# A change to a kernel

A Trainium2 kernel in raw Bass. Each change is traced through the code before it is run; then its result is given, and at the end why.

## The inputs

From the reference program:

~~~python
D_MODEL = 1024
BATCH = 1
SEQ = 1024
DEPTH = 2
DEC_BATCH = 1
DEC_SEQ = 64
PAST_LEN = 128
CHUNK = 64
PLE_DIM = 256
ALPHA = (2 * DEPTH) ** 0.25
BETA = (8 * DEPTH) ** -0.25
NORM_EPS = 1e-5
A_WIDTH = D_MODEL // 2
A_BLOCKS = 8
A_BLOCK_DIM = A_WIDTH // A_BLOCKS
A_CONV = 4
A_C = 8.0
B_HEADS = 4
B_HEAD_DIM = 128
B_WIDTH = B_HEADS * B_HEAD_DIM
B_CONV = 4
C_HEAD_DIM = 64
C_WIDTH = D_MODEL // 2
C_HEADS = C_WIDTH // C_HEAD_DIM
C_DECAY_LORA = 64
C_AAA_LORA = 64
C_GATE_LORA = 128
C_LNX_EPS = 64e-5
C_PROJ = 3 * C_WIDTH + C_DECAY_LORA + C_AAA_LORA + C_GATE_LORA
D_HEADS = 4
D_Q_LORA = 384
D_KV_LORA = 256
D_NOPE = 128
D_ROPE = 64
D_V = 128
D_WIDTH = D_HEADS * D_V
D_PROJ = D_Q_LORA + D_KV_LORA + D_ROPE
MLA_SCALE = (D_NOPE + D_ROPE) ** -0.5
ROPE_THETA = 10000.0
Q_BLOCK = 128
D_FF = 2816
FFN_CONV = 3
IN0 = 2 * A_WIDTH + 4 * B_WIDTH + 2 * B_HEADS
IN1 = C_PROJ + D_PROJ
kernel_name = 'hybrid_streaming_encoder_step'
~~~

The reference program's inputs, by name, type and shape:

~~~text
x_prompt: float32 [1, 1024, 1024]
x_sample: float32 [1, 64, 1024]
state_a_conv: float32 [1, 3, 512]
state_a_h: float32 [1, 512]
state_b_conv: float32 [1, 3, 1536]
state_b_s: float32 [1, 4, 128, 128]
state_c_shift: float32 [1, 1, 1792]
state_c_s: float32 [1, 8, 64, 64]
cache_d_ckv: float32 [1, 128, 256]
cache_d_krope: float32 [1, 128, 64]
state_ffn_conv: float32 [2, 1, 2, 5632]
p_prompt: float32 [2, 1, 1024, 256]
p_sample: float32 [2, 1, 64, 256]
w_in0: float32 [1024, 3080]
a_conv_w: float32 [4, 512]
a_conv_b: float32 [512]
a_w_r: float32 [8, 64, 64]
a_b_r: float32 [512]
a_w_i: float32 [8, 64, 64]
a_b_i: float32 [512]
a_lambda: float32 [512]
b_conv_w: float32 [4, 1536]
b_a_log: float32 [4]
b_dt_bias: float32 [4]
b_norm_g: float32 [128]
w_out0: float32 [1024, 1024]
w_in1: float32 [1024, 2496]
c_mu: float32 [1792]
c_w0: float32 [512]
c_w2: float32 [64, 512]
c_a0: float32 [512]
c_a2: float32 [64, 512]
c_g2: float32 [128, 512]
c_k_k: float32 [512]
c_k_a: float32 [512]
c_r_k: float32 [8, 64]
c_lnx_g: float32 [512]
c_lnx_b: float32 [512]
d_qa_g: float32 [384]
d_w_qb: float32 [384, 768]
d_kva_g: float32 [256]
d_w_kvb: float32 [256, 1024]
w_out1: float32 [1024, 1024]
ln_mix_g: float32 [2, 1024]
ln_mix_b: float32 [2, 1024]
ffn_w_up: float32 [2, 1024, 5632]
ffn_conv_w: float32 [2, 3, 5632]
ffn_conv_b: float32 [2, 5632]
ffn_w_down: float32 [2, 2816, 1024]
ln_ffn_g: float32 [2, 1024]
ln_ffn_b: float32 [2, 1024]
ple_w_gate: float32 [2, 1024, 1024]
ple_b_gate: float32 [2, 1024]
ple_w_proj: float32 [2, 256, 1024]
~~~

## The kernel

This version passes the check below. Parts that the changes do not touch are left out, as marked.

~~~python
def _np():
    import numpy as np
    return np
def column_plan():
    names = [("a_conv_w0", 4), ("a_conv_w1", 4), ("a_conv_w2", 4), ("a_conv_w3", 4)]
    plan, at = {}, 0
    for name, n in [("conv0_w0", 16), ("conv0_w1", 16), ("conv0_w2", 16), ("conv0_w3", 16), ("conv0_b", 16),
                    ("a_b_r", 4), ("a_b_i", 4), ("a_lambda", 4), ("b_norm_g", 1), ("c_mu", 14), ("c_w0", 4), ("c_a0", 4),
                    ("c_k_k", 4), ("c_k_a", 4), ("c_r_k", 4), ("c_lnx_g", 4), ("c_lnx_b", 4), ("d_qa_g", 3), ("d_kva_g", 2)]:
        plan[name] = at
        at += n
    for layer in range(2):
# ... lines 13 to 18 left out
    plan, at = {}, 0
# ... lines 20 to 27 left out
    plan, at = {}, 0
# ... lines 29 to 32 left out
S0, P0, NT = 4, 72, 1096
def lay_out(inp):
    np = _np()
# ... lines 36 to 50 left out
    def full(w):
        for m in range(w.shape[1] // 128):
            units.append(unit(w[:, m * 128:(m + 1) * 128]))
# ... lines 54 to 65 left out
        downs(10)
    def ple(layer):
# ... lines 68 to 74 stand in the diff
    w1 = a["w_in1"]
    full(w1[:, :1792])
    full(w1[:, 1792:2432])
    full(np.concatenate([w1[:, 2432:2496], w1[:, 2432:2496]], 1))
# ... lines 79 to 91 left out
    def col(v):
        return np.asarray(v).reshape(-1, 128).T
# ... lines 94 to 114 left out
    small = np.zeros((128, nsmall), f32)
# ... lines 116 to 126 left out
    swap = np.zeros((128, 128), f32)
    swap[(t // 64) * 64 + (t % 64 + 32) % 64, t] = 1
    sput("half_swap", swap)
    sput("pair_upper", (t[:, None] % 64 <= np.arange(64)[None, :]).astype(f32))
# ... lines 131 to 141 stand in the diff
    sput("hist_conv0", hist.reshape(3, 16, 128).transpose(2, 1, 0))
    sput("h0", a["state_a_h"].reshape(4, 128).T)
# ... lines 144 to 146 left out
    pos = np.zeros(NT, f32)
# ... lines 148 to 167 left out
def gather(r):
    np = _np()
    op, _ = out_plan()
    def rows(v, at, n):
        return np.ascontiguousarray(v[:, :, at:at + n].transpose(2, 1, 0).reshape(1, n, -1))
    def kept(name, tiles, each):
        return r["kept"][:, op[name]:op[name] + tiles * each].reshape(128, tiles, each)
# ... lines 175 to 178 left out
    for at in (3, 0):
        out.append(rows(conv[:, 0:4], at, 3))
    for at in (1, 0):
        out.append(rows(h, at, 1)[0])
    for at in (3, 0):
# ... lines 184 to 186 left out
    for at in (1, 0):
# ... lines 188 to 193 left out
    for at in (2, 0):
        out.append(np.stack([rows(f[:, i * 44:(i + 1) * 44], at, 2) for i in range(2)]))
    return tuple(out)
def build(nc, io, NU):
# ... lines 198 to 202 left out
    ds = bass.ds
    NB, BW = 4, NT // 4
    TILE = NT * 4
    cp, NCOL = column_plan()
    sp_, NSMALL = small_plan()
# ... lines 208 to 212 left out
    with ctx:
        def sb(name, shape, dt=F32):
            return ctx.enter_context(nc.sbuf_tensor(name, shape, dt))
        def sem(name):
            return ctx.enter_context(nc.semaphore(name))
        RAW = sb("RAW", [128, 2, 1024])
        WHI = sb("WHI", [128, 2, 1024], F32R)
        WLO = sb("WLO", [128, 2, 1024], F32R)
# ... lines 221 to 227 stand in the diff
        LAM = sb("LAM", [128, 16])
        KOC = [sb("KOC%d" % p, [128, 4]) for p in range(2)]
        base = -(-nc.sbuf_base // 32) * 32
        SLAB = (nc.sbuf_usable_end - base) // 32 * 32
        PS = ctx.enter_context(nc.psum_tensor("PS", [128, 8, 512], F32))
        def at(name, shape, offset, dt=F32):
            assert offset % 32 == 0
            n = 4
            for x in shape[1:]:
                n *= x
            assert offset + n <= SLAB, (name, offset + n, SLAB)
            return nc.alloc_sbuf_tensor_at(name, shape, dt, offset=base + offset)
        XH = at("XH", [128, 8, NT], 0, F32R)
        XL = at("XL", [128, 8, NT], 8 * TILE, F32R)
        AR = 16 * TILE
# ... lines 243 to 250 stand in the diff
                [4 * TILE + n * SET for n in range(8)] + [12 * TILE + n * SET for n in range(6)]]
        def pair(name, n):
            return [at("%s%d" % (name, p), [128, 4, 128], SETS[p][n]) for p in range(2)]
        KT, QT, VT, DA, DB, EG, LM = [pair(x, n) for n, x in enumerate(("KT", "QT", "VT", "DA", "DB", "EG", "LM"))]
        TA, TT, WW, VB, KO, RR, VN = [pair(x, 7 + n) for n, x in enumerate(("TA", "TT", "WW", "VB", "KO", "RR", "VN"))]
        SP, SS = at("SP", [128, 4, 128], AR + 16 * TILE + 14 * SET), at("SS", [128, 4, 128], AR + 16 * TILE + 15 * SET)
        RN = [at("RN%d" % n, [128, NT], AR + (18 + n) * TILE) for n in range(4)]
# ... lines 258 to 323 left out
        def small(name, n, first=0):
            return SMALL[:, sp_[name] + first:sp_[name] + first + n]
        IDENT, ONES, UPPER = small("identity", 128), small("ones", 128), small("upper", 128)
        def col(name, j=0):
            return COL[:, cp[name] + j:cp[name] + j + 1]
        def col_at(name, j):
            return COL[:, ds(cp[name] + j, 1)]
        BETA = BETA36[:, :].rearrange("p (c h) -> p c h", h=4)
        PSBA = PS[:, 7, 0:72].rearrange("p (c j) -> p c j", j=8)
        def col4(name):
            return COL[:, cp[name]:cp[name] + 4]
        GATE = nc.dram_tensor("gate_rows", [4, 128, NT], F32).ap()
# ... lines 336 to 339 left out
        ZROW = nc.dram_tensor("z_rows", [4, 128, NT], F32).ap()
        params_in, x_in = sem("params_in"), sem("x_in")
        raw_in = [sem("raw_in0"), sem("raw_in1")]
        hi_split, unit_split = sem("hi_split"), sem("unit_split")
        unit_done, part_done = sem("unit_done"), sem("part_done")
        slot_act, slot_dve = sem("slot_act"), sem("slot_dve")
        xh_ready, xl_ready = sem("xh_ready"), sem("xl_ready")
        row_out = [sem("row_out0"), sem("row_out1")]
        conv_done = sem("conv_done")
        dve_step, act_step = sem("dve_step"), sem("act_step")
        ba_done, ba_copied = sem("ba_done"), sem("ba_copied")
        eps_set = sem("eps_set")
        ba_split, g_ready, ba_act, ba_vec = sem("ba_split"), sem("g_ready"), sem("ba_act"), sem("ba_vec")
        rg_done, rg_read, rg_vec, rg_act = sem("rg_done"), sem("rg_read"), sem("rg_vec"), sem("rg_act")
        silu_done, lam_vec, lam_act, gate_in = sem("silu_done"), sem("lam_vec"), sem("lam_act"), sem("gate_in")
# ... lines 355 to 360 stand in the diff
        gdn_act = [sem("gdn_act%d" % p) for p in range(2)]
# ... lines 362 to 387 left out
            "c_ready", "lora_in", "c_state_in", "c_state_set", "c_state_out")]
# ... lines 389 to 394 stand in the diff
        def down_unit(l, g):
            return OUT_UNIT[l] + 8 + 6 * g + 8
        class Stages:
            def __init__(self, *names):
                self.index = {n: k + 1 for k, n in enumerate(names)}
                self.count = len(names)
            def at(self, i, name):
                return i * self.count + self.index[name] + 1
# ... lines 403 to 412 left out
        class Steps:
# ... lines 414 to 421 left out
            def enter(self, i, per, first=0):
                self.n -= first * per
                self.i, self.per, self.start = i, per, self.n
            def leave(self, count):
                assert self.n - self.start == self.per, (self.n - self.start, self.per)
                self.n, self.i = self.start + self.per * count, None
        def banks(slot, width=BW):
            return PS[:, 4 * slot:4 * slot + 4, 0:width]
        def rows(x, width=BW):
            return x.rearrange("p (b n) -> p b n", n=width)
# ... lines 432 to 440 left out
            def at(self, j, name):
                return j[0] * self.count + (self.index[name] + self.count * j[1])
# ... lines 443 to 468 left out
        def is_first(j, p):
            return isinstance(j[0], int) and j == (0, 0) and p == 0
# ... lines 471 to 527 left out
        def matmul_unit(slot, ring, first, nk, hi, lo, width=BW):
            for b in range(NB):
                n, last = 0, None
                for k in range(nk):
                    w = slice(first + k * 128, first + (k + 1) * 128)
                    for wt, r in ((WHI, hi), (WHI, lo), (WLO, hi)):
                        last = nc.tensor.matmul(PS[:, 4 * slot + b, 0:width], wt[:, ring, w],
                                                r[:, k, b * width:(b + 1) * width],
                                                start=n == 0, stop=n == 3 * nk - 1)
                        n += 1
            return last
        @block.sync
        def _(sp):
# ... lines 541 to 595 left out
            sp.dma_start(io["kept"], KEPT[:, :]).then_inc(outs_done, 16)
            sp.wait_ge(outs_done, 16)
        @block.gpsimd
        def _(pool):
# ... lines 600 to 606 stand in the diff
                        pool.wait_ge(raw_in[s], 16 * i + 16)
                        pool.wait_ge(unit_done, 2 * i + s + 1)
                        nc.gpsimd.tensor_tensor(WHI[:, s, :], RAW[:, s, :], ZERO.to_broadcast([128, 1024]), ALU.add)\
                            .then_inc(hi_split, 1)
                        pool.wait_ge(hi_split, 2 * i + s + 1)
                        nc.gpsimd.tensor_tensor(WLO[:, s, :], RAW[:, s, :], WHI[:, s, :], ALU.subtract)\
                          .then_inc(unit_split, 1)
            def norm_low(n):
                for k in range(8):
                    pool.wait_ge(ln_hi, 2 * k + 2 + 16 * n)
                    nc.gpsimd.tensor_tensor(XL[:, k, :], Y[:, k, :], XH[:, k, :], ALU.subtract).then_inc(ln_lo, 1)
            def layer_end(l, last):
                first = OUT_UNIT[l]
                norm_low(2 * l)
                split_units((first + 10) // 2, (first + 76) // 2)
# ... lines 622 to 627 stand in the diff
                    nc.gpsimd.tensor_tensor(LM[p][:, :, :], DB[p][:, :, :], heads_of(level_mask(l)), ALU.mult).then_inc(s, 1)
# ... lines 629 to 631 left out
                elif name == "blocks":
# ... lines 633 to 635 left out
                    nc.gpsimd.tensor_tensor(QT[p][:, :, :], QT[p][:, :, :], EG[p][:, :, :], ALU.mult).then_inc(s, 1)
# ... lines 637 to 642 stand in the diff
            def c_step(name, j, p):
# ... lines 644 to 646 left out
                for h in range(2):
                    last = nc.gpsimd.tensor_tensor(A_B[p][half(h), :, half(h)], ARI[p][half(h), :, 0:64], zeros(h), ALU.add)
# ... lines 649 to 659 left out
            layer_end(1, NU // 2)
# ... lines 661 to 674 stand in the diff
                for k in range(8):
                    for x, w in ((XH, WBAH), (XL, WBAH), (XH, WBAL)):
                        last = nc.tensor.matmul(PS[:, 7, 8 * c:8 * c + 8], x[:, k, t0:t0 + 128],
# ... lines 678 to 704 stand in the diff
                    last = nc.tensor.matmul(PS[:, bank, 128 * h:128 * h + 128], lhs[:, h, :], rhs[:, h, :],
# ... lines 706 to 781 left out
            def up(l, g, unit):
                for t in range(4):
                    pe.wait_ge(unit_split, unit + t + 1)
                    matmul_unit(t % 2, t % 2, 0, 8, XH, XL).then_inc(unit_done, 1)
            def down(l, g, unit, slots=True):
                pe.wait_ge(h_done, g + 2 + 12 * l)
                for m in range(8):
                    if m % 4 == 0:
                        pe.wait_ge(unit_split, unit + m // 4 + 1)
# ... lines 791 to 795 left out
                    last.then_inc(part_done if m % 4 < 3 else unit_done, 1)
# ... lines 797 to 802 stand in the diff
                        pe.wait_ge(out_read, 2 * i + s + 1 + 10 * l)
                        matmul_unit(s, s, 0, 8, XH, XL).then_inc(unit_done, 1)
# ... lines 805 to 807 left out
                for t in range(4):
                    pe.wait_ge(unit_split, first + 8 + t + 1)
                    if t >= 2:
                        pe.wait_ge(up_read, t + 45 * l)
                    matmul_unit(t % 2, t % 2, 0, 8, XH, XL).then_inc(unit_done, 1)
                with pe.Fori(1, 11) as g:
                    for t in range(4):
                        pe.wait_ge(unit_split, 6 * g + first + 6 + t + 1)
                        pe.wait_ge(up_read, 4 * g + t + 45 * l)
                        pe.wait_ge(down_read, 8 * g - 7 + min(t, 1) + 90 * l)
                        matmul_unit(t % 2, t % 2, 0, 8, XH, XL).then_inc(unit_done, 1)
# ... lines 819 to 881 left out
            for j in range(10):
                t0 = P0 + 128 * j if j < 8 else (NT if j == 8 else S0)
# ... lines 884 to 892 left out
            def scores(i, hh, n):
                t0, nq = queries(n)
# ... lines 895 to 906 left out
            def weigh(i, hh, n):
                t0, nq = queries(n)
# ... lines 909 to 1021 left out
            for m in range(5):
# ... lines 1023 to 1028 left out
                if m:
# ... lines 1030 to 1032 left out
                    for n in range(NB):
                        last = nc.tensor.matmul(PS[:, 4 + n, 0:BW], PAIR_ONES, SQC[(m - 1) % 2][:, n * BW:(n + 1) * BW],
                                                start=True, stop=True)
                    last.then_inc(f_var, 1)
            layer_end(1)
# ... lines 1038 to 1132 stand in the diff
                t0 = tile_columns(j, p)
                if name == "decays":
                    if not starts_set(j):
                        act.wait_ge(gdn_pe[p], G_PE.before(j))
                    for first, x in ((8, KT), (4, QT), (12, VT)):
                        last = nc.scalar.activation(x[p][:, :, 0:n], XCQ[:, first:first + 4, ds(t0, n)], ACT.Copy)
                    last.then_inc(s, 1)
                elif name == "diffs":
                    act.wait_ge(gdn_dve[p], G_DVE.at(j, "diff"))
                    nc.scalar.activation(DA[p][:, :, :], DA[p][:, :, :], ACT.Exp)
                    nc.scalar.activation(DB[p][:, :, :], DB[p][:, :, :], ACT.Exp, scale=-1.0)
                    nc.scalar.activation(KOC[p][:, :], KOC[p][:, :], ACT.Exp)
                    nc.scalar.activation(EG[p][:, :, :], per_head(b), ACT.Exp).then_inc(s, 1)
                elif name == "grams":
                    act.wait_ge(s, G_ACT.at(j, "exps"))
                    act.wait_ge(gdn_pe[p], G_PE.at(j, "k_turned"))
                    for h in range(4):
                        last = nc.scalar.activation(KO[p][:, h, :], PS[:, b + 3, 128 * h:128 * h + 128], ACT.Copy,
                                                    scale=KOC[p][:, h:h + 1])
# ... lines 1152 to 1211 left out
            def chunk(l, g, unit, first=False):
                for t in range(4):
# ... lines 1214 to 1219 left out
                    nc.scalar.activation(rows(CB[:, t, :]), banks(t % 2), ACT.Identity, scale=col_at("ffn_w2%d" % l, f),
                                         bias=col_at("ffn_b%d" % l, f)).then_inc(up_read, 1)
# ... lines 1222 to 1426 left out
            def f_ln(m):
# ... lines 1428 to 1432 left out
                nc.scalar.activation(CO[:, m, :], CO[:, m, :], ACT.Identity, scale=col("c_lnx_g", m),
                                     bias=col("c_lnx_b", m)).then_inc(f_act, 1)
                act.wait_ge(f_dve, F_DVE.at(m, "gated") - 1)
                nc.scalar.activation(XH[:, m, :], CO[:, m, :], ACT.Copy).then_inc(f_act, 1)
            for m in range(4):
                act.wait_ge(f_dve, F_DVE.at(m, "centred") - 1)
                nc.scalar.activation(SQC[m % 2][:, :], CO[:, m, :], ACT.Square).then_inc(f_act, 1)
                f_ln(m)
            for n, (out, p, j) in enumerate((("s_c_p", 1, (0, 7)), ("s_c_s", 0, C_SAMPLE))):
                act.wait_ge(c_dve[p], C_DVE.at(j, "m"))
                for h in range(2):
                    act.dma_start(io[out][half(h)], MB[n][half(h), :, half(h)]).then_inc(c_state_out, 16)
# ... lines 1445 to 1449 left out
            act.dma_start(io["y"], Y[:, :, :]).then_inc(y_out, 16)
            act.wait_ge(y_out, 16)
            act.wait_ge(kr_out, 16)
        @block.vector
# ... lines 1454 to 1483 stand in the diff
                                         small("dt_bias", 36).rearrange("p (c h) -> p c h", h=4), ALU.add))
            nc.vector.scalar_tensor_tensor(GTMP[:, 1, :], GTMP[:, 0, :], -1.0, GTMP[:, 0, :], ALU.mult, ALU.max).then_inc(ba_vec, 1)
            dve.wait_ge(ba_act, 4)
# ... lines 1487 to 1528 stand in the diff
                state = SS if sample else SP
# ... lines 1530 to 1558 left out
                elif name[0] == "t":
                    dve.wait_ge(gdn_pe[p], G_PE.at(j, "tt" + name[1]))
                    nc.vector.tensor_tensor(TT[p][:, :, :], TT[p][:, :, :], per_head(b + 2), ALU.subtract).then_inc(s, 1)
                    if name != "t6":
                        dve.wait_ge(gdn_pe[p], G_PE.at(j, "ta" + name[1]))
                        nc.vector.tensor_tensor(TA[p][:, :, :], TA[p][:, :, :], per_head(b + 3), ALU.subtract).then_inc(s, 1)
                    else:
# ... lines 1566 to 1568 left out
                        nc.vector.tensor_tensor(RR[p][:, :, :], RR[p][:, :, :], VB[p][:, :, :], ALU.add).then_inc(s, 1)
                elif name == "carry2":
# ... lines 1571 to 1574 left out
                    nc.vector.tensor_tensor(state[:, :, :], state[:, :, :], per_head(b + 3), ALU.add).then_inc(s, 1)
            run_chunks(dve, g_step, G_FIRST, G_SECOND, G_SAMPLE,
                       lambda i: step.enter(i, 2 * 5, 1), lambda: step.leave(4))
            dve.wait_ge(gdn_act[1], G_ACT.at((0, 3), "out"))
            dve.wait_ge(gdn_act[0], G_ACT.at(G_SAMPLE, "out"))
# ... lines 1580 to 1586 stand in the diff
                dve.wait_ge(o_root, h + 1)
                step(nc.vector.scalar_tensor_tensor(OT[:, h, :], OT[:, h, :], col("b_norm_g"), RN[2 + h % 2][:, :],
# ... lines 1589 to 1593 left out
            def norm(n):
                dve.wait_ge(ln_mean, 1 + n)
                for k in range(8):
                    nc.vector.scalar_tensor_tensor(rows(Y[:, k, :]), banks(0), -1 / 1024, rows(Y[:, k, :]),
                                                   ALU.mult, ALU.add).then_inc(ln_sub, 1)
# ... lines 1599 to 1610 left out
            def convolve(l, g, t):
# ... lines 1612 to 1614 left out
                hist, kept = sp_["hist_ffn"] + 88 * l + 2 * f, op["ffn"] + 176 * l + 4 * f
# ... lines 1616 to 1899 left out
    arrays, io = {}, {}
    for name, v in lay_out(inputs).items():
        arrays["in_" + name] = v
        io[name] = nc.dram_tensor("in_" + name, v.shape, mybir.dt.float32, kind="ExternalInput").ap()
    for name, shape in outputs().items():
        io[name] = nc.dram_tensor("out_" + name, shape, mybir.dt.float32, kind="ExternalOutput").ap()
# ... lines 1906 to 1908 left out
~~~

## The check

Each version is built for the chip and then run in the instruction-level simulator with its race detector on. The run must end, and the outputs must be finite and agree with the reference within bounds. A version can fail by a data race, a semaphore race, a deadlock, NaN or inf, wrong values, a read of memory that it has not written, or a refusal by the build. The simulator fills memory that was never written with NaN and refuses most reads of bytes that still belong to an earlier tile.

## Change 1, to the kernel above

~~~diff
--- before.py
+++ after.py
@@ -68,7 +68,10 @@
         for d in range(2):
             units.append(unit(a["ple_w_proj"][layer][:, d * 512:(d + 1) * 512]))
         full(a["ple_w_gate"][layer])
-    full(a["w_in0"][:, :3072])
+    full(a["w_in0"][:, :2048])
+    for m in range(4):
+        for first in (2048, 2560):
+            full(a["w_in0"][:, first + 128 * m:first + 128 * m + 128])
     full(a["w_out0"])
     ffn(0)
     ple(0)
@@ -131,11 +134,11 @@
     sput("pair_strict", (t[:, None] % 64 < np.arange(64)[None, :]).astype(f32))
     sput("pair_identity", (t[:, None] % 64 == np.arange(64)[None, :]).astype(f32))
     sput("w_beta_alpha", a["w_in0"][:, 3072:3080].reshape(8, 128, 8).transpose(1, 0, 2))
-    w_gates = np.zeros((128, 2, 4, 128), f32)
+    w_gates = np.zeros((128, 4, 2, 128), f32)
     for g, key in enumerate(("a_w_r", "a_w_i")):
         for b in range(8):
             h = (b % 2) * 64
-            w_gates[h:h + 64, g, b // 2, h:h + 64] = a[key][b]
+            w_gates[h:h + 64, b // 2, g, h:h + 64] = a[key][b]
     sput("dt_bias", np.broadcast_to(a["b_dt_bias"], (128, 9, 4)))
     sput("a_log", np.broadcast_to(a["b_a_log"], (128, 9, 4)))
     hist = np.concatenate([a["state_a_conv"][0], a["state_b_conv"][0]], 1)
@@ -221,7 +224,7 @@
         COL = sb("COL", [128, NCOL])
         SMALL = sb("SMALL", [128, NSMALL])
         KEPT = sb("KEPT", [128, NKEPT])
-        EPS = sb("EPS", [128, 4])
+        EPS = sb("EPS", [128, 5])
         WBAH, WBAL = sb("WBAH", [128, 64], F32R), sb("WBAL", [128, 64], F32R)
         BETA36, GTMP, GB = sb("BETA36", [128, 36]), sb("GTMP", [128, 3, 36]), sb("GB", [128, 36])
         GC, EGC, NBEG = sb("GC", [128, 36]), sb("EGC", [128, 36]), sb("NBEG", [128, 36])
@@ -243,8 +246,8 @@
         X32 = at("X32", [128, 8, NT], AR)
         XCQ = at("XCQ", [128, 16, NT], AR)
         U0 = at("U0", [128, 2, NT], AR + 16 * TILE)
-        RGW = at("RGW", [128, 2, 4, 128], AR + 16 * TILE)
         MIX = [at("MIX%d" % n, [128, NT], AR + (18 + n) * TILE) for n in range(5)]
+        RGW = at("RGW", [128, 2, 128], AR + 23 * TILE)
         OT = at("OT", [128, 4, NT], AR)
         SET = 4 * 128 * 4
         SETS = [[AR + 16 * TILE + n * SET for n in range(14)],
@@ -355,6 +358,7 @@
         gates_in, kept_ready = sem("gates_in"), sem("kept_ready")
         outs_done = sem("outs_done")
         sq_ready, norm_sum, norm_root, norm_done = sem("sq_ready"), sem("norm_sum"), sem("norm_root"), sem("norm_done")
+        norm_read, rg_split = sem("norm_read"), sem("rg_split")
         gdn_staged, pad_zeroed, state_in = sem("gdn_staged"), sem("pad_zeroed"), sem("state_in")
         gdn_pe = [sem("gdn_pe%d" % p) for p in range(2)]
         gdn_dve = [sem("gdn_dve%d" % p) for p in range(2)]
@@ -389,6 +393,8 @@
         c_in, c_pe, c_act, c_dve, c_pool = [[sem("%s%d" % (x, p)) for p in range(2)] for x in (
             "c_in", "c_pe", "c_act", "c_dve", "c_pool")]
         x_hi, x_lo, x_out, y_out = sem("x_hi"), sem("x_lo"), sem("x_out"), sem("y_out")
+        def in_unit(u):
+            return u + 3
         OUT_UNIT, OUT_PART = (24, 108 + 26), (0, 72 + 5)
         def up_unit(l, g):
             return OUT_UNIT[l] + 8 + 6 * g - 2
@@ -600,7 +606,7 @@
             ZERO = EPS[:, 3:4]
             def zeros(h):
                 return EPS[half(h), 3:4].unsqueeze(2).to_broadcast([64, 4, 64])
-            pool.wait_ge(eps_set, 4)
+            pool.wait_ge(eps_set, 5)
             def split_units(first, last):
                 with pool.Fori(first, last) as i:
                     for s in range(2):
@@ -622,6 +628,7 @@
                 norm_low(2 * l + 1)
                 split_units((first + 76) // 2, last)
             split_units(0, OUT_UNIT[0] // 2 + 1)
+            SPLIT_STEPS = ["blocks", "w1", "w2", "w3"]
             def g_step(name, j, p):
                 s = gdn_pool[p]
                 def masked(l):
@@ -637,6 +644,14 @@
                 elif name[0] == "w" and name != "w6":
                     pool.wait_ge(gdn_pe[p], G_PE.at(j, name))
                     masked(int(name[1]) + 1)
+                if is_first(j, p) and name in SPLIT_STEPS:
+                    m = SPLIT_STEPS.index(name)
+                    pool.wait_ge(rg_vec, 5)
+                    nc.gpsimd.tensor_tensor(XH[:, m, 4:NT], XCQ[:, m, 4:NT], ZERO.to_broadcast([128, NT - 4]), ALU.add)\
+                      .then_inc(rg_split, 1)
+                    pool.wait_ge(rg_split, 2 * m + 1)
+                    nc.gpsimd.tensor_tensor(XL[:, m, 4:NT], XCQ[:, m, 4:NT], XH[:, m, 4:NT], ALU.subtract)\
+                      .then_inc(rg_split, 1)
             run_chunks(pool, g_step, G_FIRST, G_SECOND, G_SAMPLE)
             split_units(OUT_UNIT[0] // 2 + 1, (OUT_UNIT[0] + 10) // 2)
             layer_end(0, OUT_UNIT[1] // 2 + 1)
@@ -661,14 +676,10 @@
         @block.tensor
         def _(pe):
             pe.sem_inc(unit_done, 2)
+            pe.sem_inc(rg_done, 2)
+            pe.sem_inc(norm_sum, 2)
+            pe.wait_ge(ba_split, 1)
             pe.wait_ge(xl_ready, 8)
-            with pe.Fori(0, 12) as i:
-                for s in range(2):
-                    pe.wait_ge(unit_split, 2 * i + s + 1)
-                    pe.wait_ge(slot_act, 2 * i + s + 1)
-                    matmul_unit(s, s, 0, 8, XH, XL).then_inc(unit_done, 1)
-            pe.wait_ge(slot_act, 26)
-            pe.wait_ge(ba_split, 1)
             for c in range(9):
                 t0 = P0 + 128 * c if c < 8 else S0
                 n = 0
@@ -678,27 +689,52 @@
                                                 w[:, 8 * k:8 * k + 8], start=n == 0, stop=n == 23)
                         n += 1
             last.then_inc(ba_done, 1)
+            def in_units(i):
+                for s in range(2):
+                    pe.wait_ge(unit_split, 2 * i + s + 1)
+                    pe.wait_ge(slot_act, 2 * i + s + 1)
+                    if isinstance(i, int):
+                        pe.wait_ge(ba_act, 1)
+                        pe.wait_ge(ba_vec, 1)
+                    matmul_unit(s, s, 0, 8, XH, XL).then_inc(unit_done, 1)
+            in_units(0)
+            with pe.Fori(1, 2) as i:
+                in_units(i)
             pe.wait_ge(g_ready, 1)
+            pe.wait_ge(slot_act, in_unit(3))
             nc.tensor.matmul(PS[:, 7, 128:164], UPPER, GB[:, :], start=True, stop=True).then_inc(ba_done, 1)
-            pe.wait_ge(gates_in, 16)
-            for m in range(4):
-                if m:
-                    pe.wait_ge(rg_read, 2 * m)
+            pe.wait_ge(ba_copied, 1)
+            with pe.Fori(2, 4) as i:
+                in_units(i)
+            with pe.Fori(4, 8) as i:
+                for s in range(2):
+                    pe.wait_ge(rg_read, 2 * i - 7 + s)
+                    pe.wait_ge(unit_split, 2 * i + s + 1)
+                    pe.wait_ge(slot_act, 2 * i + s + 1)
+                    matmul_unit(s, s, 0, 8, XH, XL).then_inc(unit_done, 1)
+                pe.wait_ge(gates_in, 16 * i - 48)
+                pe.wait_ge(conv_done, 6)
                 for g in range(2):
-                    if g:
-                        pe.wait_ge(ba_copied, 2)
+                    pe.wait_ge(slot_act, in_unit(2 * i + g))
                     for b in range(NB):
-                        last = nc.tensor.matmul(PS[:, 4 * g + b, 0:BW], RGW[:, g, m, :],
-                                                XCQ[:, m, b * BW:(b + 1) * BW], start=True, stop=True)
+                        last = nc.tensor.matmul(PS[:, 4 * g + b, 0:BW], RGW[:, g, :],
+                                                XCQ[:, ds(i - 4, 1), b * BW:(b + 1) * BW].rearrange("p a n -> p (a n)"),
+                                                start=True, stop=True)
                     last.then_inc(rg_done, 1)
-            for j in range(8):
-                pe.wait_ge(sq_ready, j + 1)
-                if j >= 2:
-                    pe.wait_ge(norm_root, j - 1)
-                for b in range(NB):
-                    last = nc.tensor.matmul(PS[:, 4 * (j % 2) + b, 0:BW], ONES, RN[j % 2][:, b * BW:(b + 1) * BW],
-                                            start=True, stop=True)
-                last.then_inc(norm_sum, 1)
+            pe.wait_ge(rg_read, 10)
+            with pe.Fori(8, 12) as i:
+                for s in range(2):
+                    pe.wait_ge(norm_read, 2 * i - 15 + s)
+                    pe.wait_ge(unit_split, 2 * i + s + 1)
+                    pe.wait_ge(slot_act, 2 * i + s + 1)
+                    matmul_unit(s, s, 0, 8, XH, XL).then_inc(unit_done, 1)
+                for s in range(2):
+                    pe.wait_ge(sq_ready, 2 * i - 15 + s)
+                    pe.wait_ge(slot_act, in_unit(2 * i + s))
+                    for b in range(NB):
+                        last = nc.tensor.matmul(PS[:, 4 * s + b, 0:BW], ONES, RN[s][:, b * BW:(b + 1) * BW],
+                                                start=True, stop=True)
+                    last.then_inc(norm_sum, 1)
             pe.wait_ge(norm_root, 8)
             def by_head(bank, lhs, rhs, start=True, stop=True):
                 for h in range(4):
@@ -797,6 +833,8 @@
             def layer_end(l):
                 first = OUT_UNIT[l]
                 pe.wait_ge(mix_ready[l], 4)
+                if l == 0:
+                    pe.wait_ge(rg_split, 8)
                 with pe.Fori(0, 4) as i:
                     for s in range(2):
                         pe.wait_ge(unit_split, first + 2 * i + s + 1)
@@ -1038,95 +1076,104 @@
         @block.scalar
         def _(act):
             step = Steps(act, act_step)
-            def root(j):
-                act.wait_ge(norm_sum, j + 1)
-                if j >= 2:
-                    act.wait_ge(norm_done, j - 1)
-                step(nc.scalar.activation(rows(RN[2 + j % 2][:, :]), banks(j % 2), ACT.Ln, bias=EPS[:, 1:2]))
-                nc.scalar.activation(RN[2 + j % 2][:, :], RN[2 + j % 2][:, :], ACT.Exp, scale=-0.5).then_inc(norm_root, 1)
-            act.wait_ge(eps_set, 4)
-            act.sem_inc(slot_act, 2)
+            act.wait_ge(eps_set, 5)
+            for free in (slot_act, rg_read, norm_read):
+                act.sem_inc(free, 2)
             for s in range(2):
                 act.sem_inc(row_out[s], 16)
             for k in range(8):
                 act.wait_ge(x_in, 128)
                 nc.scalar.activation(XH[:, k, :], X32[:, k, :], ACT.Copy).then_inc(xh_ready, 1)
-            with act.Fori(0, 2) as i:
-                for s in range(2):
-                    act.wait_ge(unit_done, 2 * i + s + 3)
-                    act.wait_ge(row_out[s], 16 * i + 16)
-                    nc.scalar.activation(rows(U0[:, s, :]), banks(s), ACT.Gelu_apprx_tanh).then_inc(slot_act, 1)
-                    act.wait_ge(slot_act, 2 * i + s + 3)
-                    act.dma_start(GATE[ds(2 * i + s, 1), :, :].rearrange("a p n -> p (a n)"), U0[:, s, :])\
-                       .then_inc(row_out[s], 16)
-            act.wait_ge(params_in, 32)
-            for s in range(2):
-                act.wait_ge(row_out[s], 48)
-            with act.Fori(0, 8) as i:
-                for s in range(2):
-                    act.wait_ge(unit_done, 2 * i + s + 7)
-                    act.wait_ge(conv_done, 2 * i + s + 1)
-                    nc.scalar.activation(rows(U0[:, s, :]), banks(s), ACT.Copy)
-                    nc.scalar.activation(rows(XCQ[:, ds(2 * i + s, 1), :].rearrange("p a n -> p (a n)")), banks(s),
-                                         ACT.Identity, scale=col_at("conv0_w3", 2 * i + s),
-                                         bias=col_at("conv0_b", 2 * i + s)).then_inc(slot_act, 1)
-            with act.Fori(0, 2) as i:
-                for s in range(2):
-                    act.wait_ge(unit_done, 2 * i + s + 23)
-                    act.wait_ge(conv_done, 18)
-                    act.wait_ge(row_out[s], 16 * i + 48)
-                    nc.scalar.activation(rows(U0[:, s, :]), banks(s), ACT.Silu).then_inc(slot_act, 1)
-                    act.wait_ge(slot_act, 2 * i + s + 23)
-                    act.dma_start(ZROW[ds(2 * i + s, 1), :, :].rearrange("a p n -> p (a n)"), U0[:, s, :])\
-                       .then_inc(row_out[s], 16)
-            for m in range(4, 16):
-                nc.scalar.activation(XCQ[:, m, 4:NT], XCQ[:, m, 4:NT], ACT.Silu).then_inc(silu_done, 1)
-            for s in range(2):
-                act.wait_ge(row_out[s], 80)
-            act.dma_start(RGW[:, :, :, :], io["w_gates"]).then_inc(gates_in, 16)
             act.wait_ge(ba_done, 1)
             nc.scalar.activation(BETA, PSBA[:, :, 0:4], ACT.Sigmoid).then_inc(ba_act, 1)
             act.wait_ge(ba_vec, 1)
             nc.scalar.activation(GTMP[:, 1, :], GTMP[:, 1, :], ACT.Exp, scale=-1.0).then_inc(ba_act, 1)
             nc.scalar.activation(GTMP[:, 2, :], small("a_log", 36), ACT.Exp).then_inc(ba_act, 1)
+            act.wait_ge(lam_vec, 1)
+            nc.scalar.activation(LAM[:, 4:8], LAM[:, 4:8], ACT.Exp, scale=-1.0).then_inc(lam_act, 1)
             act.wait_ge(ba_act, 2)
             nc.scalar.activation(GTMP[:, 1, :], GTMP[:, 1, :], ACT.Ln, bias=1.0).then_inc(ba_act, 1)
+            act.wait_ge(lam_act, 1)
+            nc.scalar.activation(LAM[:, 4:8], LAM[:, 4:8], ACT.Ln, bias=1.0).then_inc(lam_act, 1)
+            with act.Fori(0, 2) as i:
+                for s in range(2):
+                    act.wait_ge(unit_done, in_unit(2 * i + s))
+                    act.wait_ge(row_out[s], 16 * i + 16)
+                    nc.scalar.activation(rows(U0[:, s, :]), banks(s), ACT.Gelu_apprx_tanh).then_inc(slot_act, 1)
+                    act.wait_ge(slot_act, in_unit(2 * i + s))
+                    act.dma_start(GATE[ds(2 * i + s, 1), :, :].rearrange("a p n -> p (a n)"), U0[:, s, :])\
+                       .then_inc(row_out[s], 16)
             act.wait_ge(ba_done, 2)
             nc.scalar.activation(GC[:, :], PS[:, 7, 128:164], ACT.Copy).then_inc(ba_copied, 1)
             act.wait_ge(ba_copied, 1)
             nc.scalar.activation(EGC[:, :], GC[:, :], ACT.Exp).then_inc(ba_copied, 1)
-            act.wait_ge(lam_vec, 1)
-            nc.scalar.activation(LAM[:, 4:8], LAM[:, 4:8], ACT.Exp, scale=-1.0).then_inc(lam_act, 1)
-            act.wait_ge(lam_act, 1)
-            nc.scalar.activation(LAM[:, 4:8], LAM[:, 4:8], ACT.Ln, bias=1.0).then_inc(lam_act, 1)
-            act.wait_ge(lam_vec, 2)
-            for m in range(4):
-                act.wait_ge(rg_done, 2 * m + 1)
-                if m:
-                    act.wait_ge(rg_vec, 4 * m)
-                    act.wait_ge(gate_in, 16 * m)
-                act.dma_start(MIX[4][:, :], GATE[m]).then_inc(gate_in, 16)
-                nc.scalar.activation(rows(MIX[0][:, :]), banks(0), ACT.Sigmoid, bias=col("a_b_r", m)).then_inc(rg_read, 1)
+            def tap(s, j):
+                nc.scalar.activation(rows(U0[:, s, :]), banks(s), ACT.Copy)
+                nc.scalar.activation(rows(XCQ[:, ds(j, 1), :].rearrange("p a n -> p (a n)")), banks(s), ACT.Identity,
+                                     scale=col_at("conv0_w3", j), bias=col_at("conv0_b", j)).then_inc(slot_act, 1)
+            for s in range(2):
+                act.wait_ge(row_out[s], 48)
+            with act.Fori(0, 2) as i:
+                for s in range(2):
+                    act.wait_ge(unit_done, in_unit(4 + s) + 2 * i)
+                    act.wait_ge(conv_done, 2 * i + s + 1)
+                    tap(s, 2 * i + s)
+            with act.Fori(0, 4) as m:
                 act.wait_ge(rg_done, 2 * m + 2)
-                nc.scalar.activation(rows(MIX[1][:, :]), banks(1), ACT.Sigmoid, bias=col("a_b_i", m)).then_inc(rg_read, 1)
-                act.wait_ge(rg_read, 2 * m + 1)
-                nc.scalar.activation(MIX[2][:, :], MIX[0][:, :], ACT.Exp, scale=LAM[:, 8 + m:9 + m]).then_inc(rg_act, 1)
-                nc.scalar.activation(MIX[3][:, :], MIX[0][:, :], ACT.Tanh, scale=LAM[:, 12 + m:13 + m]).then_inc(rg_act, 1)
-                act.wait_ge(rg_vec, 4 * m + 2)
-                nc.scalar.activation(MIX[3][:, :], MIX[3][:, :], ACT.Sqrt, scale=2.0).then_inc(rg_act, 1)
-                act.wait_ge(rg_vec, 4 * m + 3)
-                nc.scalar.activation(XH[:, m, 4:NT], MIX[0][:, 4:NT], ACT.Copy).then_inc(xh_ready, 1)
-            act.wait_ge(rg_vec, 16)
-            for j in range(8):
-                act.wait_ge(silu_done, j + 1)
-                if j >= 2:
-                    act.wait_ge(norm_sum, j - 1)
-                nc.scalar.activation(RN[j % 2][:, :], XCQ[:, 4 + j, :], ACT.Square).then_inc(sq_ready, 1)
-                if j:
-                    root(j - 1)
-            root(7)
+                act.dma_start(RGW[:, :, :], io["w_gates"][:, ds(m, 1), :, :].rearrange("p a g n -> p (a g) n"))\
+                   .then_inc(gates_in, 16)
+                for s in range(2):
+                    act.wait_ge(unit_done, in_unit(8 + s) + 2 * m)
+                    act.wait_ge(conv_done, 2 * m + s + 5)
+                    tap(s, 2 * m + s + 4)
+                act.wait_ge(rg_vec, m + 1)
+                act.dma_start(MIX[4][:, :], GATE[ds(m, 1), :, :].rearrange("a p n -> p (a n)")).then_inc(gate_in, 16)
+                for g, bias in enumerate(("a_b_r", "a_b_i")):
+                    act.wait_ge(rg_done, 2 * m + g + 3)
+                    nc.scalar.activation(rows(MIX[g][:, :]), banks(g), ACT.Sigmoid, bias=col_at(bias, m)).then_inc(rg_read, 1)
+                act.wait_ge(rg_read, 2 * m + 3)
+                nc.scalar.activation(MIX[3][:, :], MIX[0][:, :], ACT.Tanh, scale=LAM[:, ds(12 + m, 1)]).then_inc(rg_act, 1)
+                act.wait_ge(rg_act, 6 * m + 1)
+                nc.scalar.activation(MIX[2][:, :], MIX[3][:, :], ACT.Ln, bias=1.0).then_inc(rg_act, 1)
+                act.wait_ge(rg_act, 6 * m + 2)
+                nc.scalar.activation(MIX[3][:, :], MIX[3][:, :], ACT.Ln, bias=EPS[:, 4:5], scale=2.0).then_inc(rg_act, 1)
+                nc.scalar.activation(MIX[2][:, :], MIX[2][:, :], ACT.Exp, scale=-0.5).then_inc(rg_act, 1)
+                act.wait_ge(rg_act, 6 * m + 3)
+                nc.scalar.activation(MIX[3][:, :], MIX[3][:, :], ACT.Exp, scale=0.5).then_inc(rg_act, 1)
+                nc.scalar.activation(MIX[0][:, :], MIX[0][:, :], ACT.Exp, scale=LAM[:, ds(8 + m, 1)]).then_inc(rg_act, 1)
+            act.wait_ge(conv_done, 14)
+            with act.Fori(0, 4) as n:
+                for s in range(2):
+                    x = XCQ[:, ds(4 + 2 * n + s, 1), 4:NT]
+                    nc.scalar.activation(x, x, ACT.Silu).then_inc(silu_done, 1)
+                act.wait_ge(rg_vec, 5)
+                for s in range(2):
+                    act.wait_ge(silu_done, 3 * n + s + 1)
+                    act.wait_ge(norm_sum, 2 * n + s + 1)
+                    nc.scalar.activation(RN[s][:, :], XCQ[:, ds(4 + 2 * n + s, 1), :].rearrange("p a n -> p (a n)"),
+                                         ACT.Square).then_inc(sq_ready, 1)
+                act.wait_ge(unit_done, in_unit(16) + 2 * n)
+                act.wait_ge(conv_done, n + 14)
+                tap(0, 12 + n)
+                act.wait_ge(unit_done, in_unit(17) + 2 * n)
+                act.wait_ge(row_out[1], 16 * n + 48)
+                nc.scalar.activation(rows(U0[:, 1, :]), banks(1), ACT.Silu).then_inc(slot_act, 1)
+                act.wait_ge(slot_act, in_unit(17) + 2 * n)
+                act.dma_start(ZROW[ds(n, 1), :, :].rearrange("a p n -> p (a n)"), U0[:, 1, :]).then_inc(row_out[1], 16)
+                act.wait_ge(conv_done, n + 15)
+                x = XCQ[:, ds(12 + n, 1), 4:NT]
+                nc.scalar.activation(x, x, ACT.Silu).then_inc(silu_done, 1)
+                for s in range(2):
+                    act.wait_ge(norm_sum, 2 * n + s + 3)
+                    act.wait_ge(norm_done, 2 * n + s + 1)
+                    nc.scalar.activation(rows(RN[2 + s][:, :]), banks(s), ACT.Ln, bias=EPS[:, 1:2]).then_inc(norm_read, 1)
+                for s in range(2):
+                    act.wait_ge(norm_read, 2 * n + s + 3)
+                    nc.scalar.activation(RN[2 + s][:, :], RN[2 + s][:, :], ACT.Exp, scale=-0.5).then_inc(norm_root, 1)
+            act.wait_ge(row_out[1], 112)
             act.dma_start(SS[:, :, :], io["s_b"]).then_inc(state_in, 16)
-            act.wait_ge(norm_done, 8)
+            act.wait_ge(norm_done, 10)
+            act.wait_ge(silu_done, 12)
             def g_step(name, j, p):
                 s, b = gdn_act[p], 4 * p
                 n = 64 if is_sample(j, G_SAMPLE) else 128
@@ -1454,30 +1501,19 @@
         def _(dve):
             step = Steps(dve, dve_step)
             dve.sem_inc(conv_done, 2)
-            for n, e in enumerate((1e-5, 1e-6, 64e-5, 0.0)):
+            dve.sem_inc(rg_vec, 1)
+            dve.sem_inc(norm_done, 2)
+            for n, e in enumerate((1e-5, 1e-6, 64e-5, 0.0, 1e-34)):
                 nc.vector.memset(EPS[:, n:n + 1], e).then_inc(eps_set, 1)
+            dve.wait_ge(params_in, 32)
+            step(nc.vector.tensor_copy(WBAH[:, :], small("w_beta_alpha", 64)))
+            nc.vector.tensor_tensor(WBAL[:, :], small("w_beta_alpha", 64), WBAH[:, :], ALU.subtract).then_inc(ba_split, 1)
+            lam = col4("a_lambda")
+            nc.vector.scalar_tensor_tensor(LAM[:, 4:8], lam, -1.0, lam, ALU.mult, ALU.max).then_inc(lam_vec, 1)
+            step(nc.vector.tensor_scalar(LAM[:, 0:4], lam, -1.0, 0.0, ALU.mult, ALU.max))
             for k in range(8):
                 dve.wait_ge(xh_ready, k + 1)
                 nc.vector.tensor_tensor(XL[:, k, :], X32[:, k, :], XH[:, k, :], ALU.subtract).then_inc(xl_ready, 1)
-            dve.wait_ge(params_in, 32)
-            step(nc.vector.tensor_copy(WBAH[:, :], small("w_beta_alpha", 64)))
-            nc.vector.tensor_tensor(WBAL[:, :], small("w_beta_alpha", 64), WBAH[:, :], ALU.subtract).then_inc(ba_split, 1)
-            with dve.Fori(0, 8) as i:
-                step.enter(i, 10)
-                for s in range(2):
-                    dve.wait_ge(slot_act, 2 * i + s + 7)
-                    step(nc.vector.tensor_copy(U0[:, s, S0 - 3:S0],
-                                               SMALL[:, ds(sp_["hist_conv0"] + 6 * i + 3 * s, 3)]))
-                    kept = op["conv0"] + 12 * i + 6 * s
-                    step(nc.vector.tensor_copy(KEPT[:, ds(kept, 3)], U0[:, s, S0 + 61:S0 + 64]))
-                    step(nc.vector.tensor_copy(KEPT[:, ds(kept + 3, 3)], U0[:, s, NT - 3:NT]))
-                    y = XCQ[:, ds(2 * i + s, 1), 4:NT].rearrange("p a n -> p (a n)")
-                    for j in (1, 2):
-                        step(nc.vector.scalar_tensor_tensor(y, U0[:, s, 4 - j:NT - j], col_at("conv0_w%d" % (3 - j), 2 * i + s),
-                                                            y, ALU.mult, ALU.add))
-                    nc.vector.scalar_tensor_tensor(y, U0[:, s, 1:NT - 3], col_at("conv0_w0", 2 * i + s), y,
-                                                   ALU.mult, ALU.add).then_inc(conv_done, 1)
-            step.leave(8)
             dve.wait_ge(ba_done, 1)
             dve.wait_ge(ba_act, 1)
             step(nc.vector.tensor_tensor(GTMP[:, 0, :].rearrange("p (c h) -> p c h", h=4), PSBA[:, :, 4:8],
@@ -1487,42 +1523,60 @@
             step(nc.vector.scalar_tensor_tensor(GTMP[:, 0, :], GTMP[:, 0, :], 0.0, GTMP[:, 1, :], ALU.max, ALU.add))
             step(nc.vector.scalar_tensor_tensor(GB[:, :], GTMP[:, 0, :], -1.0, GTMP[:, 2, :], ALU.mult, ALU.mult))
             nc.vector.memset(GB[64:128, 32:36], 0.0).then_inc(g_ready, 1)
-            dve.wait_ge(ba_copied, 2)
-            step(nc.vector.scalar_tensor_tensor(NBEG[:, :], EGC[:, :], -1.0, BETA36[:, :], ALU.mult, ALU.mult))
-            lam = col4("a_lambda")
-            nc.vector.scalar_tensor_tensor(LAM[:, 4:8], lam, -1.0, lam, ALU.mult, ALU.max).then_inc(lam_vec, 1)
-            step(nc.vector.tensor_scalar(LAM[:, 0:4], lam, -1.0, 0.0, ALU.mult, ALU.max))
             dve.wait_ge(lam_act, 2)
             step(nc.vector.tensor_tensor(LAM[:, 0:4], LAM[:, 0:4], LAM[:, 4:8], ALU.add))
             step(nc.vector.tensor_scalar(LAM[:, 12:16], LAM[:, 0:4], 8.0, None, ALU.mult))
-            nc.vector.tensor_scalar(LAM[:, 8:12], LAM[:, 0:4], -8.0, None, ALU.mult).then_inc(lam_vec, 1)
-            for m in range(4):
-                dve.wait_ge(rg_read, 2 * m + 2)
-                step(nc.vector.tensor_tensor(MIX[1][:, 4:NT], MIX[1][:, 4:NT], XCQ[:, m, 4:NT], ALU.mult))
-                dve.wait_ge(rg_act, 3 * m + 2)
-                step(nc.vector.tensor_scalar(MIX[0][:, :], MIX[3][:, :], 1.0, None, ALU.add))
-                nc.vector.reciprocal(MIX[0][:, :], MIX[0][:, :]).then_inc(rg_vec, 1)
-                dve.wait_ge(rg_vec, 4 * m + 1)
-                step(nc.vector.tensor_tensor(MIX[3][:, :], MIX[3][:, :], MIX[0][:, :], ALU.mult))
-                nc.vector.tensor_scalar(MIX[3][:, :], MIX[3][:, :], 1e-34, None, ALU.max).then_inc(rg_vec, 1)
-                dve.wait_ge(rg_act, 3 * m + 3)
+            step(nc.vector.tensor_scalar(LAM[:, 8:12], LAM[:, 0:4], -8.0, None, ALU.mult))
+            def convolve0(s, j, read):
+                dve.wait_ge(slot_act, read)
+                step(nc.vector.tensor_copy(U0[:, s, S0 - 3:S0], SMALL[:, ds(sp_["hist_conv0"] + 3 * j, 3)]))
+                step(nc.vector.tensor_copy(KEPT[:, ds(op["conv0"] + 6 * j, 3)], U0[:, s, S0 + 61:S0 + 64]))
+                step(nc.vector.tensor_copy(KEPT[:, ds(op["conv0"] + 3 + 6 * j, 3)], U0[:, s, NT - 3:NT]))
+                y = XCQ[:, ds(j, 1), 4:NT].rearrange("p a n -> p (a n)")
+                for k in (1, 2):
+                    step(nc.vector.scalar_tensor_tensor(y, U0[:, s, 4 - k:NT - k], col_at("conv0_w%d" % (3 - k), j),
+                                                        y, ALU.mult, ALU.add))
+                nc.vector.scalar_tensor_tensor(y, U0[:, s, 1:NT - 3], col_at("conv0_w0", j), y,
+                                               ALU.mult, ALU.add).then_inc(conv_done, 1)
+            with dve.Fori(0, 2) as i:
+                step.enter(i, 2 * 5)
+                for s in range(2):
+                    convolve0(s, 2 * i + s, in_unit(4 + s) + 2 * i)
+            step.leave(2)
+            dve.wait_ge(ba_copied, 2)
+            step(nc.vector.scalar_tensor_tensor(NBEG[:, :], EGC[:, :], -1.0, BETA36[:, :], ALU.mult, ALU.mult))
+            with dve.Fori(0, 4) as m:
+                step.enter(m, 2 * 5 + 9)
+                for s in range(2):
+                    convolve0(s, 2 * m + s + 4, in_unit(8 + s) + 2 * m)
+                dve.wait_ge(rg_read, 2 * m + 4)
+                step(nc.vector.tensor_tensor(MIX[1][:, 4:NT], MIX[1][:, 4:NT],
+                                             XCQ[:, ds(m, 1), 4:NT].rearrange("p a n -> p (a n)"), ALU.mult))
+                step(nc.vector.tensor_copy(LAM[:, 0:1], SMALL[:, ds(sp_["h0"] + m, 1)]))
+                dve.wait_ge(rg_act, 6 * m + 4)
+                step(nc.vector.tensor_tensor(MIX[1][:, 4:NT], MIX[1][:, 4:NT], MIX[2][:, 4:NT], ALU.mult))
+                dve.wait_ge(rg_act, 6 * m + 5)
                 step(nc.vector.tensor_tensor(MIX[1][:, 4:NT], MIX[1][:, 4:NT], MIX[3][:, 4:NT], ALU.mult))
-                step(nc.vector.tensor_tensor_scan(MIX[0][:, S0:S0 + 64], MIX[2][:, S0:S0 + 64], MIX[1][:, S0:S0 + 64],
-                                                  small("h0", 1, m), ALU.mult, ALU.add))
-                step(nc.vector.tensor_tensor_scan(MIX[0][:, P0:NT], MIX[2][:, P0:NT], MIX[1][:, P0:NT], 0.0,
+                dve.wait_ge(rg_act, 6 * m + 6)
+                step(nc.vector.tensor_tensor_scan(MIX[2][:, S0:S0 + 64], MIX[0][:, S0:S0 + 64], MIX[1][:, S0:S0 + 64],
+                                                  LAM[:, 0:1], ALU.mult, ALU.add))
+                step(nc.vector.tensor_tensor_scan(MIX[2][:, P0:NT], MIX[0][:, P0:NT], MIX[1][:, P0:NT], 0.0,
                                                   ALU.mult, ALU.add))
                 for n, c in enumerate((S0 + 63, NT - 1)):
-                    step(nc.vector.tensor_copy(KEPT[:, op["h"] + 2 * m + n:op["h"] + 2 * m + n + 1], MIX[0][:, c:c + 1]))
-                step(nc.vector.memset(MIX[0][:, S0 + 64:P0], 0.0))
+                    step(nc.vector.tensor_copy(KEPT[:, ds(op["h"] + n + 2 * m, 1)], MIX[2][:, c:c + 1]))
+                step(nc.vector.memset(MIX[2][:, S0 + 64:P0], 0.0))
                 dve.wait_ge(gate_in, 16 * m + 16)
-                nc.vector.tensor_tensor(MIX[0][:, 4:NT], MIX[0][:, 4:NT], MIX[4][:, 4:NT], ALU.mult).then_inc(rg_vec, 1)
-                dve.wait_ge(xh_ready, 8 + m + 1)
-                nc.vector.tensor_tensor(XL[:, m, 4:NT], MIX[0][:, 4:NT], XH[:, m, 4:NT], ALU.subtract).then_inc(rg_vec, 1)
-            for j in range(8):
-                dve.wait_ge(norm_root, j + 1)
-                x = XCQ[:, 4 + j, 4:NT]
-                nc.vector.scalar_tensor_tensor(x, x, 128.0 ** -0.5 if j < 4 else 1.0, RN[2 + j % 2][:, 4:NT],
-                                               ALU.mult, ALU.mult).then_inc(norm_done, 1)
+                nc.vector.tensor_tensor(XCQ[:, ds(m, 1), 4:NT].rearrange("p a n -> p (a n)"), MIX[2][:, 4:NT],
+                                        MIX[4][:, 4:NT], ALU.mult).then_inc(rg_vec, 1)
+            step.leave(4)
+            with dve.Fori(0, 4) as n:
+                step.enter(n, 5)
+                convolve0(0, 12 + n, in_unit(16) + 2 * n)
+                for s in range(2):
+                    dve.wait_ge(norm_root, 2 * n + s + 1)
+                    x = XCQ[:, ds(4 + 2 * n + s, 1), 4:NT].rearrange("p a n -> p (a n)")
+                    nc.vector.tensor_tensor(x, x, RN[2 + s][:, 4:NT], ALU.mult).then_inc(norm_done, 1)
+            step.leave(4)
             step(nc.vector.memset(SP[:, :, :], 0.0))
             def g_step(name, j, p):
                 s, b, sample = gdn_dve[p], 4 * p, is_sample(j, G_SAMPLE)
@@ -1580,7 +1634,7 @@
             nc.vector.memset(OT[:, :, 0:S0], 0.0)
             nc.vector.memset(OT[:, :, S0 + 64:P0], 0.0).then_inc(o_zeroed, 1)
             def o_lo(h):
-                dve.wait_ge(xh_ready, 12 + h + 1)
+                dve.wait_ge(xh_ready, 8 + h + 1)
                 nc.vector.tensor_tensor(XL[:, 4 + h, :], OT[:, h, :], XH[:, 4 + h, :], ALU.subtract).then_inc(mix_ready[0], 1)
             dve.wait_ge(z_in, 16)
             for h in range(4):
~~~

### Trace

1. Hunks in order.
- `lay_out`: units 16 to 23 alternate columns 2048+128m and 2560+128m; `w_gates` becomes `[128, 4, 2, 128]`.
- `EPS` gains column 4. `RGW` shrinks to `[128, 2, 128]` and moves to `AR + 23 * TILE`. New semaphores `norm_read`, `rg_split`; new helper `in_unit(u) = u + 3`.
- Pool: `eps_set` 5; it splits `XCQ[:, 0..3]` into `XH`/`XL` during the first chunk.
- Tensor: the beta/alpha matmuls go first, then units 0-7, units 8-15 with gates, units 16-23 with norm sums. `layer_end(0)` also waits `rg_split` 8.
- Scalar: taps, gates, SiLU, squares and roots are interleaved in loops; `Sqrt` becomes Ln/Exp.
- Vector: early `LAM` work, `convolve0`, gates with scans, norm multiplies; `o_lo` waits `8 + h + 1`.

2. Unit order. Columns 0:512 are gate (units 0-3), 512:2560 the 16 conv tiles, 2560:3072 z. Unit 16+2n is columns 2048+128n, tapped as `tap(0, 12 + n)`; unit 17+2n is z tile n, stored to `ZROW[ds(n, 1)]`. There are 16+8 = 24 units as before. The indices agree.

3. Beta/alpha in bank 7. The matmuls fill columns 0:72. Scalar reads them and raises `ba_act` to 1; Vector waits `ba_act` 1, reads, and raises `ba_vec` to 1. Units 0 and 1 wait for both. The later matmul into columns 128:164 waits `slot_act` 6, which is unit 3 read. Units 4 onward wait `ba_copied` 1. No bank conflict here.

4. Parameter readiness. Scalar's `wait_ge(params_in, 32)` is gone. Its first parameter read, `small("a_log", 36)`, follows `ba_vec` 1, which Vector raises after its own `params_in` wait. `LAM[:, 8:16]` has lost `lam_vec` 2; Vector writes it before `convolve0`, and the m=0 tap waits `conv_done` 5, so the scales exist. `LAM[:, 0:1]` is reused for h0 only after `LAM[:, 0:4]` was consumed. Closed.

5. Units 4-7. `conv_done` starts at 2. The tap of j=0 waits 1; j=2 waits 3, meaning convolution 0 has left `U0[:, 0]`. Vector waits `slot_act` 7 for unit 4, which is 2+5. `convolve0` makes five steps; `step.enter(i, 2 * 5)` agrees.

6. Gate loop, m=0 (i=4). Tensor waits `rg_read` 1 and 2 (seeded 2) and runs units 8 and 9. Scalar sees `rg_done` 2, loads `RGW`, taps j=4 and 5 at `conv_done` 5 and 6. Tensor waits `gates_in` 16 and `conv_done` 6, then `slot_act` 11 and 12, and raises `rg_done` to 3 and 4. Scalar's sigmoids raise `rg_read` to 3 and 4.
For m=1, units 10 and 11 wait `rg_read` 3 and 4, and the `RGW` reload waits `rg_done` 4. For m=3, `gates_in` 64 and `rg_done` 10 are met. No cycle appears.

7. Gate arithmetic. `rg_act` counts six a trip: Tanh, Ln, Ln, Exp, Exp, Exp. The second Ln overwrites `MIX[3]` after `6 * m + 2`, so the first Ln has read it. exp(-0.5 ln(1+t)) times exp(0.5 ln(2t+1e-34)) equals sqrt(2t/(1+t)), as before. `MIX[0]` becomes the decay after Tanh read it. Vector waits 6m+4, 6m+5 and 6m+6 before each use. The steps are 10+9, as declared. `MIX` reuse waits `rg_vec` m+1, seeded 1. The scan goes into `MIX[2]`, read beforehand by the multiply step. Closed.

8. Norm loop. For n=0, two SiLUs give `silu_done` 2; `rg_vec` 5 frees `RN`, which lies over `MIX`; the squares wait `norm_sum` 1 and 2 (seeded). Tensor's units 16 and 17 wait `norm_read` 1 and 2; the sums wait `slot_act` 19 and 20, then `norm_sum` is 3 and 4. Scalar waits those, takes Ln, and Exp raises `norm_root` to 1 and 2. `norm_done` becomes 4. For n=3 `silu_done` ends at 12, `norm_root` at 8, `norm_done` at 10 and `row_out[1]` at 48+64 = 112. The counts agree. Any reader of `row_out[0]` in omitted lines cannot be judged.

9. Memory reuse. `RGW` covers bytes 30688 to 31712 past `AR + 16 * TILE`; `SS` starts at 30720 and `SP` ends at 30720. Scalar's `SS` load and Vector's `SP` memset both follow the last gate matmul, by `rg_done` 10 and `rg_read` 10. `SETS[1]` lies within tiles 4 to 7 of `XH` and `XL`, while the split writes 0 to 3, so they do not meet.

10. Pool split. Does `OT`, which overlies `XCQ[:, 0:4]`, get written before the split reads? Tile 3 is split at "w3", ahead of later Pool steps of that chunk. The out step's position and `run_chunks` are partly omitted, so this is not closed, though the chunk's solve comes before its output. The split's second instruction waits `2 * m + 1`; the consumer waits `rg_split` 8. `XH` is no longer needed by the input units, since the chunks follow `norm_done` 10 on Scalar. `xh_ready` loses four increments and `o_lo` drops from 12 to 8, which agrees.

11. Values of the norm multiply. The old line was `scalar_tensor_tensor(x, x, 128.0 ** -0.5 if j < 4 else 1.0, RN[2 + j % 2][:, 4:NT], ...)`: tiles 4-7, the queries, got the factor 128^-0.5. The new line is `nc.vector.tensor_tensor(x, x, RN[2 + s][:, 4:NT], ALU.mult)`. Is the factor moved elsewhere? The root is `Exp, scale=-0.5` with no bias and Ln uses `EPS[:, 1:2]` for every tile. `QT` is a plain Copy of `XCQ`. `ONES`, the conv weights and `EG` do not change. No hunk holds a replacement, and the old code passed with the factor exactly once. The queries are now 11.3 times too large.

12. Does the later normalisation hide it? `OT` is multiplied by `b_norm_g` and a root in `RN`, so a uniform factor cancels except against the epsilon. The omitted root line fixes which epsilon; no hunk rescales it. With o enlarged by sqrt(128), an epsilon of 1e-6 acts like 1e-6/128 on the old scale. Equivalently, on unscaled outputs the reference adds 1.28e-4 to the mean square and this version 1e-6. Early tokens, with a small q·k and small v, plausibly have mean squares around 1e-3 to 1e-2, giving shifts of about half a percent to several percent. The hi/lo splitting throughout suggests that tight agreement is needed. The error is finite and reaches `y` through `w_out0`.

13. Weighing. The orders and counts traced close, apart from the omitted lines. The missing query scale occurs on every schedule and is softened only by the normalisation. The forecast is that the run ends with finite values that disagree with the reference; the remaining doubt is whether the epsilon effect stays inside the bounds.

Verdict before the run: it gives wrong values (chance of passing: 25 in 100).

### Result

The version failed with a data race.

~~~text
RaceCondition: Single-core race (core 0)
WRITE(DA0_67) without proper synchronization with prior op READ(U0_53) that updates row_out1 to 112, but this WRITE only waited on row_out1 >= 96. The prior op is SDMA packets on HWDGE queue of Activation (qActDynamicHW) engines 0,1,2,3,4,5,6,7,8,9,10,11,12,13,14,15 (#15 on engine 0).
Prior Instruction I-9586 : ACT DMACopy out=[dt.float32@z_rows_set:R[Activation_tmp_9584][[1096, 128], [1, 1096]], R64[Activation_bcreg1_lo:Activation_bcreg1_hi]] in=[dt.float32@U0_53_set+1096:[[2192, 128], [1, 1096]], R64[Activation_bcreg1_lo:Activation_bcreg1_hi]] queue=qActDynamicHW mode=Copy oob_is_err=True cce_op=AluOpType.bypass single_packet=False ant_dge_precooked=True  update:S[row_out1]+=16
Current Instruction I-11995 : DVE TensorTensor wait:S[gdn_pe0]>=1 out=[dt.float32@DA0_67_set:[[512, 128], [1, 512]]] in=[dt.float32@PS_set:[[4096, 128], [1, 512]], dt.float32@GC_set:[[36, 128], [1, 4], [0, 128]]] op=AluOpType.subtract  update:S[dve_step]++1
  F
~~~

## Trying a fix

The last ZROW store reads `U0[:, 1]` and brings `row_out[1]` to 112: 16 seeded, 2 gate and 4 z stores. `U0[:, 1]` covers bytes 4384 to 8768 past `AR + 16 * TILE`; `DA[0]`, the fourth SET, covers 6144 to 8192. Vector's subtraction waits `gdn_pe0` 1, but transitively only 96, Scalar's trip-3 wait of `16 * n + 48`. The change deleted the wait for both rows ahead of the `RGW` load, which ordered every engine; its replacement sits on Scalar after the norms, which `gdn_pe0` 1 evidently does not follow. Vector needs its own 112 wait. Scalar's chunk writes already follow one; `U0[:, 0]` holds no store by then. The message is cut after "F". Step 11's lost query factor is restored as well, at the `QT` copy, since one multiply in a loop cannot tell queries from keys.

~~~diff
--- before.py
+++ after.py
@@ -1183,5 +1183,6 @@
                         act.wait_ge(gdn_pe[p], G_PE.before(j))
                     for first, x in ((8, KT), (4, QT), (12, VT)):
-                        last = nc.scalar.activation(x[p][:, :, 0:n], XCQ[:, first:first + 4, ds(t0, n)], ACT.Copy)
+                        last = nc.scalar.activation(x[p][:, :, 0:n], XCQ[:, first:first + 4, ds(t0, n)], ACT.Copy,
+                                                    scale=128.0 ** -0.5 if x is QT else 1.0)
                     last.then_inc(s, 1)
                 elif name == "diffs":
@@ -1578,4 +1579,5 @@
                     nc.vector.tensor_tensor(x, x, RN[2 + s][:, 4:NT], ALU.mult).then_inc(norm_done, 1)
             step.leave(4)
+            dve.wait_ge(row_out[1], 112)
             step(nc.vector.memset(SP[:, :, :], 0.0))
             def g_step(name, j, p):
~~~

All of Vector's chunk writes now follow the last z store. Scalar issues that store without waiting for Vector's chunks, so no cycle arises, and no step count changes. The factor enters once per query, assuming no left-out line reads the query tiles of `XCQ` directly. What remains is the left-out order of Pool's splits against the first `OT` writes, and any left-out wait on `row_out[0]`, which now ends at 48 and not 80. Chance of passing: 72 in 100.

The patched version passed the check.

The pass confirms the order, and the patch cures the race. The factor at `QT` was not tested alone, and its place guesses at left-out readers. "cannot tell queries from keys" is false: a scalar operand read from a column that `ds` picks by the trip, as `col_at` does, would tell them apart in one loop. Two `Fori` loops, trips 0-1 and 2-3, would also separate them. Vector's `SP` memset now waits for the store, an overlap given up; a wait before the first `DA` write should also do, if no left-out Vector write to those bytes comes earlier; that was not run. The patched version was not run on a chip.

## Why change 1 failed

The Trainium skill's DMA page gives the rule: only the full increment says that a DMA is done. Before the change Scalar took that count ahead of the gate loads, so the gate and norm counts that Vector awaited carried it. Nothing on a chip orders the pair either. Scalar still runs a SiLU, two Ln and two Exp after the issue, so the store has probably finished; harm there is not run.

The trace in hindsight. Step 9 left out the deciding pair. It compared `RGW` with `SP` and `SS`, and `SETS[1]` with the split, but never `SETS[0]` with `U0`, whose bases are the same. Step 8 reached "48+64 = 112" and closed it as a count, without asking which engines learn that value before they write there. The printed `act.wait_ge(row_out[1], 112)` stands after the last `norm_root`, and the deleted wait for 80 stood before the gates; that move showed the gap. Step 13's "The orders and counts traced close" is thereby false.

Steps 11 and 12 did find a real second fault: the query factor was lost. The patched version puts `128.0 ** -0.5` on the `QT` copy. Whether the check's bounds would have caught the loss is not run, and the race was reported first.

To carry over. When a wait for a DMA's full count moves later on one engine, list every engine that next writes the DMA's source bytes, under any overlaid name, and check that each still inherits that count.
